# A change to a kernel

A Trainium2 kernel in Tile for eight cores. Each change is traced through the code before it is run; then its result is given, and at the end why.

## The inputs

From the reference program:

~~~python
D_MODEL = 1024
BATCH = 1
SEQ = 1024
DEPTH = 1
CHUNK = 64
LEFT_CHUNKS = 8
BAND = (LEFT_CHUNKS + 1) * CHUNK
ATT_HEADS = 8
ATT_HEAD_DIM = 64
ATT_WIDTH = ATT_HEADS * ATT_HEAD_DIM
MAX_REL = 128
LRU_WIDTH = D_MODEL
LRU_BLOCKS = 16
LRU_BLOCK = LRU_WIDTH // LRU_BLOCKS
CONV_WIDTH = 4
LRU_C = 8.0
D_FF = 2816
N_SUB = 3
EPS = 1e-6
PROJ_SIZES = (ATT_WIDTH, ATT_WIDTH, ATT_WIDTH, LRU_WIDTH, LRU_WIDTH, D_MODEL, D_MODEL)
PROJ_WIDTH = sum(PROJ_SIZES)
kernel_name = "hybrid_chunked_attn_rglru_macaron_block"
_drawn_inputs = setup_float32
def setup_float32(seed: int = 0) -> dict:
    key = jax.random.key(0)
    ks = jax.random.split(key, 24)
    L, D, F, W = DEPTH, D_MODEL, D_FF, LRU_WIDTH
    nrm = lambda k, shape, fan_in: jax.random.normal(k, shape, jnp.float32) * (fan_in ** -0.5)
    u = jax.random.uniform(ks[20], (L, W), jnp.float32, 0.9, 0.999)
    p = u ** (1.0 / LRU_C)
    lam = jnp.log(p) - jnp.log1p(-p)
    return {
        "x": jax.random.normal(ks[0], (BATCH, SEQ, D), jnp.float32),
        "c": jax.random.normal(ks[1], (BATCH, D), jnp.float32),
        "w_ada": nrm(ks[2], (L, D, N_SUB * 3 * D), D) * 0.5,
        "b_ada": 0.02 * jax.random.normal(ks[3], (L, N_SUB * 3 * D), jnp.float32),
        "norm_pre": 1.0 + 0.05 * jax.random.normal(ks[4], (L, N_SUB, D), jnp.float32),
        "norm_post": 1.0 + 0.05 * jax.random.normal(ks[5], (L, N_SUB, D), jnp.float32),
        "ffn1_w_gu": nrm(ks[6], (L, D, 2 * F), D),
        "ffn1_w_down": nrm(ks[7], (L, F, D), F),
        "w_in": nrm(ks[8], (L, D, PROJ_WIDTH), D),
        "rel_bias": 0.5 * jax.random.normal(ks[9], (L, ATT_HEADS, 2 * MAX_REL + 1), jnp.float32),
        "conv_w": nrm(ks[10], (L, CONV_WIDTH, W), CONV_WIDTH),
        "conv_b": 0.02 * jax.random.normal(ks[11], (L, W), jnp.float32),
        "lru_wa": nrm(ks[12], (L, LRU_BLOCKS, LRU_BLOCK, LRU_BLOCK), LRU_BLOCK),
        "lru_ba": 0.02 * jax.random.normal(ks[13], (L, W), jnp.float32),
        "lru_wx": nrm(ks[14], (L, LRU_BLOCKS, LRU_BLOCK, LRU_BLOCK), LRU_BLOCK),
        "lru_bx": 0.02 * jax.random.normal(ks[15], (L, W), jnp.float32),
        "lru_lambda": lam,
        "w_att_o": nrm(ks[16], (L, ATT_WIDTH, D), ATT_WIDTH),
        "w_rec_o": nrm(ks[17], (L, W, D), W),
        "w_out": nrm(ks[18], (L, D, D), D),
        "ffn2_w_gu": nrm(ks[19], (L, D, 2 * F), D),
        "ffn2_w_down": nrm(ks[21], (L, F, D), F),
    }
def setup_float32(seed=0):
    import zlib
    import numpy as np
    out = dict(_drawn_inputs(seed))
    spreads = {}
    factors = {'norm_post': 3.156, 'rel_bias': 3.193, 'conv_b': 3.043, 'lru_ba': 26.935, 'lru_bx': 8.0}
    for name, (base, spread) in spreads.items():
        noise = np.random.default_rng([zlib.crc32(name.encode()), seed]).standard_normal(out[name].shape)
        drawn = base * np.exp(spread * noise) if base else spread * noise
        out[name] = __import__('jax').numpy.asarray(drawn.astype(out[name].dtype))
    for name, factor in factors.items():
        out[name] = (out[name] * factor).astype(out[name].dtype)
    return out
def setup_inputs():
    return {k: jnp.asarray(v).astype(jnp.bfloat16) for k, v in setup_float32(0).items()}
~~~

## The kernel

This version passes the check below.

~~~python
import concourse.bass as bass
from concourse import mybir
from concourse.kernels.custom_comms.operand import DstId, get_peer_info, remote_transfer
from concourse.libnrt import PhysicalAddress, logical_to_physical_core_id
BF = mybir.dt.bfloat16
F32 = mybir.dt.float32
ACTF = mybir.ActivationFunctionType
ALU = mybir.AluOpType
AX = mybir.AxisListType
EIGHT = ("core_a", "core_b", "hbm")
D = 1024
DFF = 2816
FL = DFF // 8
EPS = 1e-6
NEG = -1.0e30
def input_shard_spec():
    return {
        "x": (None, EIGHT, None),
        "c": (None, EIGHT),
        "w_ada": (None, EIGHT, None),
        "rel_bias": (None, EIGHT, None),
        "conv_w": (None, None, EIGHT),
        "conv_b": (None, EIGHT),
        "lru_wa": (None, EIGHT, None, None),
        "lru_ba": (None, EIGHT),
        "lru_wx": (None, EIGHT, None, None),
        "lru_bx": (None, EIGHT),
        "lru_lambda": (None, EIGHT),
    }
def kernel(tc, ins, outs):
    nc = tc.nc
    out = outs[0]
    GROUP = [list(range(8))]
    pid = nc.sync.partition_id()
    from contextlib import ExitStack
    with ExitStack() as es:
        P = lambda name, bufs=1, **k: es.enter_context(tc.sbuf_pool(name=name, bufs=bufs, **k))
        dst = P("dst")
        cst = P("cst")
        wts = P("wts")
        reg = P("reg")
        work = P("work", 2)
        psum = es.enter_context(tc.psum_pool(name="mm", bufs=4))
        psum2 = es.enter_context(tc.psum_pool(name="mm2", bufs=2))
        es.enter_context(tc.manual_schedule(engines={mybir.EngineType.PE}))
        hta = dst.tile([128, 8, 8, 128], BF, name="hta")
        htb = dst.tile([128, 8, 8, 128], BF, name="htb")
        ract = dst.tile([128, 22, 128], BF, name="ract")
        rrec = dst.tile([128, 8, 128], BF, name="rrec")
        rg = dst.tile([128, 8, 256], BF, name="rg")
        ratt = dst.tile([128, 4, 128], BF, name="ratt")
        rmod0 = dst.tile([128, 8, 16], F32, name="rmod0")
        rmod1 = dst.tile([128, 8, 56], F32, name="rmod1")
        def after(dma, *insts):
            for i in insts:
                tc.add_manual_dep(dma.ins, i.ins.name, mybir.DependencyInfo(mybir.DependencyClass.Sync, mybir.DependencyReason.DATA),
                                  reason="load behind the exchange")
        def behind(inst, prev):
            tc.add_manual_dep(inst.ins, prev.ins.name, mybir.DependencyInfo(mybir.DependencyClass.NoSync, mybir.DependencyReason.DATA),
                              reason="issue order")
            return inst
        xb0 = cst.tile([128, 1024], BF, name="xb0")
        nc.sync.dma_start(out=xb0[:], in_=ins["x"][0])
        ccol = cst.tile([128, 1], BF, name="ccol")
        nc.sync.dma_start(out=ccol[:], in_=ins["c"][0].rearrange("(p o) -> p o", o=1))
        rb = cst.tile([1, 257], BF, name="rb")
        rflip = cst.tile([128, 2], BF, name="rflip")
        ada = wts.tile([128, 9216], BF, name="ada", tag="A")
        nc.sync.dma_start(out=ada[:, 0:2048], in_=ins["w_ada"][0][:, 0:2048])
        def load_gu(name):
            g = wts.tile([128, 8, FL], BF, name=name + "g", tag="wg")
            u = wts.tile([128, 8, FL], BF, name=name + "u", tag="wu")
            src = ins[name][0]
            d = nc.sync.dma_start(out=g[:], in_=src[:, bass.ds(pid * FL, FL)].rearrange("(k p) f -> p k f", p=128))
            second = lambda: nc.sync.dma_start(out=u[:], in_=src[:, bass.ds(pid * FL + DFF, FL)].rearrange("(k p) f -> p k f", p=128))
            return g, u, d, second
        wg1, wu1, _, load_u1 = load_gu("ffn1_w_gu")
        vrow = cst.tile([128, 128], BF, name="vrow")
        nc.sync.dma_start(out=vrow[0:72, :], in_=ins["b_ada"][0].rearrange("(j p) -> j p", p=128))
        nc.sync.dma_start(out=vrow[72:96, :], in_=ins["norm_pre"][0].rearrange("s (j p) -> (s j) p", p=128))
        nc.sync.dma_start(out=vrow[96:120, :], in_=ins["norm_post"][0].rearrange("s (j p) -> (s j) p", p=128))
        def load_down(name, *behind):
            t = reg.tile([128, 22, 1024], BF, name=name, offset=0)
            src = ins[name][0].rearrange("(R t q) d -> t R q d", t=22, q=16)
            for a in range(22):
                after(nc.sync.dma_start(out=t[:, a, :], in_=src[a]), *behind)
            return t
        vrow2 = cst.tile([8, 128], BF, name="vrow2")
        wina = wts.tile([128, 8, 384], BF, name="wina")
        winb = wts.tile([128, 8, 320], BF, name="winb")
        win = ins["w_in"][0]
        def load_win(dst_ap, base, n):
            d = nc.sync.dma_start(out=dst_ap, in_=win[:, bass.ds(pid * n + base, n)].rearrange("(k p) f -> p k f", p=128))
            after(d, lastac)
        def load_mixer():
            load_win(wina[:, :, 128:256], 1536, 128)
            load_win(wina[:, :, 0:64], 0, 64)
            load_win(wina[:, :, 64:128], 512, 64)
            load_win(wina[:, :, 256:384], 2560, 128)
            load_win(winb[:, :, 0:64], 1024, 64)
            load_win(winb[:, :, 64:192], 3584, 128)
            load_win(winb[:, :, 192:320], 4608, 128)
        ident = cst.tile([128, 128], BF, name="ident")
        anti = cst.tile([128, 128], BF, name="anti")
        halfi = cst.tile([128, 128], BF, name="halfi")
        ones = cst.tile([128, 128], BF, name="ones")
        nhalf = cst.tile([128, 1], F32, name="nhalf")
        warm = cst.tile([128, 1], F32, name="warm")
        nc.vector.memset(nhalf[:], -0.5)
        nc.scalar.activation(out=warm[:], in_=nhalf[:], func=ACTF.Silu)
        nc.vector.memset(ident[:], 0.0)
        nc.vector.memset(ones[:], 1.0)
        nc.vector.memset(anti[:], 0.0)
        nc.vector.memset(halfi[:], 0.0)
        for t, v, pat, base in ((ident, 1.0, -1, 0), (anti, 1.0, 1, -127), (halfi, 0.5, -1, 0)):
            nc.gpsimd.affine_select(out=t[:], in_=t[:], compare_op=ALU.not_equal, fill=v, base=base,
                                    pattern=[[pat, 128]], channel_multiplier=1)
        bh = cst.tile([128, 640], BF, name="bh")
        wab = cst.tile([128, 128], BF, name="wab")
        wxb = cst.tile([128, 128], BF, name="wxb")
        def load_small():
            nc.sync.dma_start(out=rflip[:], in_=ins["rel_bias"][0, 0, 0:256].rearrange("(a p) -> p a", p=128))
            nc.sync.dma_start(out=rb[:], in_=ins["rel_bias"][0])
            nc.sync.dma_start(out=vrow2[0:4, :], in_=ins["conv_w"][0])
            for i, n in enumerate(["conv_b", "lru_ba", "lru_bx", "lru_lambda"]):
                nc.sync.dma_start(out=vrow2[4 + i:5 + i, :], in_=ins[n][:, :])
            nc.gpsimd.memset(wab[:], 0.0)
            nc.gpsimd.memset(wxb[:], 0.0)
            for b in range(2):
                s = slice(64 * b, 64 * b + 64)
                nc.sync.dma_start(out=wab[s, s], in_=ins["lru_wa"][0, b])
                nc.sync.dma_start(out=wxb[s, s], in_=ins["lru_wx"][0, b])
        def position_bias():
            rrow = cst.tile([1, 768], BF, name="rrow")
            rr = nc.vector.tensor_copy(out=rrow[:, 0:512], in_=rb[:, 256:257].to_broadcast([1, 512]))
            behind(rr, last0[2])
            pfl = psum.tile([1, 256], F32, name="pfl", tag="mm")
            nc.tensor.matmul(pfl[:, 0:128], lhsT=rflip[:, 1:2], rhs=anti[:], start=True, stop=True)
            nc.tensor.matmul(pfl[:, 128:256], lhsT=rflip[:, 0:1], rhs=anti[:], start=True, stop=True)
            nc.vector.tensor_copy(out=rrow[:, 512:768], in_=pfl[:])
            rdram = nc.dram_tensor("rdram", [768], BF)
            nc.sync.dma_start(out=rdram[:].rearrange("(o n) -> o n", o=1), in_=rrow[:])
            hankel = bass.AP(tensor=rdram, offset=0, ap=[[1, 128], [1, 640]])
            nc.sync.dma_start(out=bh[:], in_=hankel)
        es.enter_context(tc.collective(
            replica_groups=GROUP,
            shared_outs=[hta[:], htb[:], ract[:], rrec[:], rg[:], ratt[:], rmod0[:], rmod1[:]],
            sems=28,
        ))
        cc = tc._current_collective
        semi = iter(cc.sems)
        def send(dst_ap, src_ap, acq, **kw):
            s = next(semi)
            inc = cc.remote_dma_broadcast_einops(dst_ap, src_ap, remote_sem=s, **kw)
            cc.wait_inc(s, inc, acquire=[acq])
        def rsqrt(ms):
            r = work.tile([128, 1], F32, name="rstd")
            nc.gpsimd.tensor_tensor(out=r[:], in0=ms, in1=nhalf[:], op=ALU.pow)
            return r
        PIECES = ((0, 1), (1, 3), (3, 6), (6, 8))
        def keep_warm(n):
            pw = psum2.tile([128, 512], F32, name="pw", tag="ps")
            for i in range(n):
                nc.tensor.matmul(pw[:], lhsT=ident[:], rhs=xb0[:, 0:512], start=True, stop=True)
        def transposes(srcs, scl, shf, hsrc, ht):
            last = []
            for n, (k0, k1) in enumerate(PIECES):
                pt = psum.tile([128, k1 - k0, 128], F32, name="ptn", tag="mm")
                for kk in range(k0, k1):
                    for i, (xs, dg) in enumerate(srcs):
                        nc.tensor.matmul(pt[:, kk - k0, :], lhsT=xs[:, kk * 128:(kk + 1) * 128], rhs=dg[:], start=(i == 0), stop=(i == len(srcs) - 1))
                if scl is None:
                    eng = nc.scalar.copy if n % 2 else nc.vector.tensor_copy
                    last.append(eng(out=hsrc[:, k0:k1, :], in_=pt[:]))
                else:
                    for kk in range(k0, k1):
                        o = hsrc[:, kk, :]
                        sc, sf = scl[:, kk:kk + 1], shf[:, kk:kk + 1]
                        if n % 2:
                            last.append(nc.scalar.activation(out=o, in_=pt[:, kk - k0, :], func=ACTF.Identity, scale=sc, bias=sf))
                        else:
                            last.append(nc.vector.tensor_scalar(out=o, in0=pt[:, kk - k0, :], scalar1=sc, scalar2=sf, op0=ALU.mult, op1=ALU.add))
                dv = ht[:, :, k0:k1, :]
                send(dv.rearrange("p r k t -> p r (k t)"), hsrc[:, k0:k1, :].rearrange("p k t -> p (k t)"), dv,
                     repeat="R p f -> S p R f")
            return last
        cact = cst.tile([128, 1], BF, name="cact")
        nc.scalar.activation(out=cact[:], in_=ccol[:], func=ACTF.Silu)
        hs0 = work.tile([128, 8, 128], BF, name="hs", tag="hs", bufs=1)
        junk = work.tile([128, 1024], BF, name="junk", tag="junk", bufs=1)
        ss0 = cst.tile([128, 1], F32, name="ss0")
        ss1 = cst.tile([128, 1], F32, name="ss1")
        nc.scalar.activation(out=junk[:, 0:512], in_=xb0[:, 0:512], func=ACTF.Square, accum_out=ss0[:])
        nc.vector.scalar_tensor_tensor(out=junk[:, 512:1024], in0=xb0[:, 512:1024], scalar=1.0, in1=xb0[:, 512:1024],
                                       op0=ALU.mult, op1=ALU.mult, accum_out=ss1[:])
        nc.vector.tensor_scalar_add(out=ss1[:], in0=ss1[:], scalar1=D * EPS)
        sxx = cst.tile([128, 1], F32, name="sxx0")
        nc.vector.tensor_scalar(out=sxx[:], in0=ss0[:], scalar1=ss1[:], scalar2=1.0 / D, op0=ALU.add, op1=ALU.mult)
        r0 = rsqrt(sxx[:])
        dg0 = work.tile([128, 128], BF, name="dgn")
        nc.vector.tensor_scalar_mul(out=dg0[:], in0=ident[:], scalar1=r0[:])
        def ada_piece(j0, j1, rm):
            n = j1 - j0
            pm = psum.tile([128, n], F32, name="pm", tag="mm")
            for j in range(n):
                nc.tensor.matmul(pm[:, j:j + 1], lhsT=ada[:, (j0 + j) * 128:(j0 + j + 1) * 128], rhs=cact[:], start=True, stop=True)
            sm = cst.tile([128, n], F32, name=f"sm{j0}")
            cp = nc.vector.tensor_copy(out=sm[:], in_=pm[:])
            send(rm[:], sm[:], rm[:], repeat="R p f -> S p R f")
            return cp
        smc = ada_piece(0, 16, rmod0)
        last0 = transposes([(xb0, dg0)], None, None, hs0, hta)
        after(load_u1(), *last0)
        mod = cst.tile([128, 72], F32, name="mod")
        scl0 = cst.tile([128, 8], F32, name="scl0")
        arrived = []
        def bulk1():
            d = nc.sync.dma_start(out=ada[:, 2048:9216], in_=ins["w_ada"][0][:, 2048:9216])
            after(d, *arrived)
            load_small()
            return load_down("ffn1_w_down", *arrived)
        wreco = wts.tile([128, 8, 1024], BF, name="wreco")
        watto = wts.tile([128, 4, 1024], BF, name="watto")
        pvec = psum.tile([128, 128], F32, name="pvec", tag="mm")
        nc.tensor.matmul(pvec[:, 0:120], lhsT=vrow[0:120, :], rhs=ident[0:120, 0:120], start=True, stop=True)
        vec = cst.tile([128, 128], F32, name="vec")
        nc.vector.tensor_copy(out=vec[:, 0:120], in_=pvec[:, 0:120])
        def mod_finish(j0, j1, rm):
            nc.vector.tensor_reduce(out=mod[:, j0:j1], in_=rm[:].rearrange("p r j -> p j r"), axis=AX.X, op=ALU.add)
            nc.vector.tensor_add(out=mod[:, j0:j1], in0=mod[:, j0:j1], in1=vec[:, j0:j1])
        scl = [scl0] + [cst.tile([128, 8], F32, name=f"scl{s}") for s in (1, 2)]
        gcol = [cst.tile([128, 8], F32, name=f"gcol{s}") for s in range(3)]
        grow = [cst.tile([128, 1024], BF, name=f"grow{s}") for s in range(3)]
        shf = [mod[:, 24 * s:24 * s + 8] for s in range(3)]
        def mk_scl(s):
            nc.vector.scalar_tensor_tensor(out=scl[s][:], in0=mod[:, 24 * s + 8:24 * s + 16], scalar=1.0,
                                           in1=vec[:, 72 + 8 * s:80 + 8 * s], op0=ALU.add, op1=ALU.mult)
        def mk_gate(s):
            nc.vector.scalar_tensor_tensor(out=gcol[s][:], in0=mod[:, 24 * s + 16:24 * s + 24], scalar=(0.5, 1.0, 0.5)[s],
                                           in1=vec[:, 96 + 8 * s:104 + 8 * s], op0=ALU.mult, op1=ALU.mult)
            dgg = work.tile([128, 8, 128], BF, name="dgg", tag="junk", bufs=1)
            nc.vector.tensor_tensor(out=dgg[:], in0=ident[:].unsqueeze(1).to_broadcast([128, 8, 128]),
                                    in1=gcol[s][:].unsqueeze(2).to_broadcast([128, 8, 128]), op=ALU.mult)
            pb = psum2.tile([128, 1024], F32, name="pb", tag="ps")
            for h in range(2):
                nc.tensor.matmul(pb[:, h * 512:(h + 1) * 512], lhsT=ones[:], rhs=dgg[:, 4 * h:4 * h + 4, :], start=True, stop=True)
            nc.scalar.copy(out=grow[s][:], in_=pb[:])
        mod_finish(0, 16, rmod0)
        mk_scl(0)
        for k in range(8):
                v = hta[:, :, k, :]
                i = nc.vector.tensor_scalar(out=v, in0=v, scalar1=scl[0][:, k:k + 1], scalar2=shf[0][:, k:k + 1], op0=ALU.mult, op1=ALU.add)
                if k == 0:
                    arrived.append(i)
        wd1 = bulk1()
        dcw = cst.tile([128, 4, 128], BF, name="dcw")
        hba = cst.tile([128, 2], F32, name="hba")
        sp = cst.tile([128, 1], F32, name="sp")
        ch = cst.tile([128, 1], F32, name="ch")
        nch = cst.tile([128, 1], F32, name="nch")
        def lru_vectors():
            pvec = psum.tile([128, 128], F32, name="pvec", tag="mm")
            nc.tensor.matmul(pvec[:, 0:8], lhsT=vrow2[:], rhs=ident[0:8, 0:8], start=True, stop=True)
            nc.vector.tensor_copy(out=vec[:, 120:128], in_=pvec[:, 0:8])
            for j in range(4):
                nc.vector.tensor_scalar_mul(out=dcw[:, j, :], in0=ident[:], scalar1=vec[:, 120 + j:121 + j])
            nc.vector.tensor_scalar_mul(out=hba[:], in0=vec[:, 125:127], scalar1=0.5)
            nc.scalar.activation(out=sp[:], in_=vec[:, 127:128], func=ACTF.Softplus, scale=-1.0)
            nc.vector.tensor_scalar_mul(out=ch[:], in0=sp[:], scalar1=-4.0)
            nc.vector.tensor_scalar_mul(out=nch[:], in0=sp[:], scalar1=2.0)
        TS = ((0, 8), (8, 16), (16, 22))
        def ffn_up(ht, wg, wu, hook=None, g_first=False):
            tiles = []
            def g_mm(i, ks):
                t0, t1 = TS[i]
                m = (t1 - t0) * 16
                if len(tiles) <= i:
                    tiles.append((m, [psum.tile([128, 512], F32, name="pg", tag="mm") for _ in range(2)]))
                for k in ks:
                    for h in range(2):
                        nc.tensor.matmul(tiles[i][1][h][0:m, :], lhsT=wg[:, k, t0 * 16:t1 * 16], rhs=ht[:, 4 * h:4 * h + 4, k, :], start=(k == 0), stop=(k == 7))
            def u_mm(i, ks, pu):
                t0, t1 = TS[i]
                m = (t1 - t0) * 16
                for k in ks:
                    for h in range(2):
                        nc.tensor.matmul(pu[0:m, h, :], lhsT=wu[:, k, t0 * 16:t1 * 16], rhs=ht[:, 4 * h:4 * h + 4, k, :], start=(k == 0), stop=(k == 7))
            if g_first:
                g_mm(0, range(8))
                g_mm(1, range(8))
            for i, (t0, t1) in enumerate(TS):
                if i == 2 and hook is not None:
                    hook()
                cs = slice(t0 * 16, t1 * 16)
                pu = psum2.tile([128, 2, 512], F32, name="pu", tag="ps")
                for k in range(8):
                    if not (g_first and i < 2):
                        g_mm(i, (k,))
                    u_mm(i, (k,), pu)
                m, pg = tiles[i]
                ac = work.tile([128, 1024], BF, name="ac")
                for h in range(2):
                    sg = work.tile([128, 512], BF, name="sg")
                    nc.scalar.activation(out=sg[0:m, :], in_=pg[h][0:m, :], func=ACTF.Silu)
                    la = nc.vector.tensor_tensor(out=ac[0:m, h * 512:(h + 1) * 512], in0=pu[0:m, h, :], in1=sg[0:m, :], op=ALU.mult)
                dv = ract[:, t0:t1, :]
                send(dv, ac[0:m].rearrange("p (s f) -> p s f", s=8), dv, rearrange="R (t q) S f -> S (R q) t f", sizes=dict(q=16))
            return la
        COLSF = (slice(0, 512), slice(512, 896), slice(896, 1024))
        COLSM = (slice(0, 512), slice(512, 768), slice(768, 1024))
        def out_tiles(cols):
            return [psum.tile([128, c.stop - c.start], F32, name="py", tag="mm") for c in cols]
        def ffn_down(wd, hook=None):
            py = out_tiles(COLSF)
            for i, (t0, t1, h) in enumerate(((0, 8, 0), (8, 16, 0), (0, 16, 1), (16, 22, 0), (16, 22, 1), (0, 22, 2))):
                for t in range(t0, t1):
                    nc.tensor.matmul(py[h][:], lhsT=ract[:, t, :], rhs=wd[:, t, COLSF[h]], start=(t == 0), stop=(t == 21))
                if hook is not None:
                    hook(i)
            return py
        def norm_chain(py, hcs, s, x_f, x_b, sxx, xname, final=False):
            ssy = work.tile([128, 3], F32, name="ssy", bufs=1)
            syy = work.tile([128, 3], F32, name="syy", bufs=1)
            sxy = work.tile([128, 3], F32, name="sxy", bufs=1)
            yg = work.tile([128, 1024], BF, name="yg", bufs=1)
            sy0 = work.tile([128, 1], F32, name="sy0", bufs=1)
            w = lambda h: hcs[h].stop - hcs[h].start
            dve, act = [], []
            def run(seq, inst):
                if seq:
                    behind(inst, seq[-1])
                seq.append(inst)
            def square(dst_t, src, h):
                junk = work.tile([128, 512], BF, name="junka", tag="junka")
                run(act, nc.scalar.activation(out=junk[:, 0:w(h)], in_=src, func=ACTF.Square, scale=1.0 / 32, accum_out=dst_t[:, h:h + 1]))
            def gated(h):
                run(dve, nc.vector.tensor_tensor(out=yg[:, hcs[h]], in0=py[h][:], in1=grow[s][:, hcs[h]], op=ALU.mult))
            def cross(h):
                junk = work.tile([128, 512], BF, name="junkv", tag="junkv")
                run(dve, nc.vector.scalar_tensor_tensor(out=junk[:, 0:w(h)], in0=yg[:, hcs[h]], scalar=2.0 / D, in1=x_b[:, hcs[h]],
                                                        op0=ALU.mult, op1=ALU.mult, accum_out=sxy[:, h:h + 1]))
            add = lambda o, i0, i1: run(dve, nc.vector.tensor_add(out=o, in0=i0, in1=i1))
            ms = work.tile([128, 1], F32, name="ms")
            for h in range(3):
                square(ssy, py[h][:], h)
                if h == 1:
                    if not final:
                        square(syy, yg[:, hcs[0]], 0)
                elif h == 2:
                    add(ms[:], sy0[:], ssy[:, 2:3])
                    r = rsqrt(ms[:])
                gated(h)
                if h == 0:
                    run(dve, nc.vector.tensor_scalar_add(out=sy0[:], in0=ssy[:, 0:1], scalar1=EPS))
                elif h == 1:
                    add(sy0[:], sy0[:], ssy[:, 1:2])
                if not final:
                    cross(h)
            if not final:
                for h in (1, 2):
                    square(syy, yg[:, hcs[h]], h)
                    add(sxy[:, 0:1], sxy[:, 0:1], sxy[:, h:h + 1])
                    add(syy[:, 0:1], syy[:, 0:1], syy[:, h:h + 1])
            if final:
                x3 = work.tile([128, 1024], BF, name=xname, tag="junk", bufs=1)
                for h in range(4):
                    hc = slice(h * 256, (h + 1) * 256)
                    nc.vector.scalar_tensor_tensor(out=x3[:, hc], in0=yg[:, hc], scalar=r[:], in1=x_f[:, hc], op0=ALU.mult, op1=ALU.add)
                return x3
            t1 = work.tile([128, 1], F32, name="t1", bufs=1)
            nc.vector.tensor_scalar(out=t1[:], in0=syy[:, 0:1], scalar1=r[:], scalar2=sxy[:, 0:1], op0=ALU.mult, op1=ALU.add)
            sxn = cst.tile([128, 1], F32, name="sx" + xname)
            nc.vector.tensor_scalar(out=sxn[:], in0=t1[:], scalar1=r[:], scalar2=sxx[:], op0=ALU.mult, op1=ALU.add)
            r2 = rsqrt(sxn[:])
            dga = work.tile([128, 128], BF, name="dgna")
            dgb = work.tile([128, 128], BF, name="dgnb")
            nc.vector.tensor_scalar(out=dga[:], in0=ident[:], scalar1=r[:], scalar2=r2[:], op0=ALU.mult, op1=ALU.mult)
            nc.scalar.activation(out=dgb[:], in_=ident[:], func=ACTF.Copy, scale=r2[:])
            return yg, r, [(yg, dga), (x_b, dgb)], sxn
        def mod_rest():
            ada_piece(16, 72, rmod1)
            lru_vectors()
            position_bias()
        def gates(i):
            if i in (1, 2):
                mk_gate(i - 1)
        lastac = ffn_up(hta, wg1, wu1, mod_rest, g_first=True)
        load_mixer()
        after(nc.sync.dma_start(out=watto[:], in_=ins["w_att_o"][0].rearrange("(p t) d -> p t d", t=4)), lastac)
        mod_finish(16, 72, rmod1)
        mk_scl(1)
        mk_scl(2)
        py1 = ffn_down(wd1, gates)
        wout = wts.tile([128, 8, 1024], BF, name="wout", tag="A")
        yg1, rr1, srcs, sxx1 = norm_chain(py1, COLSF, 0, xb0, xb0, sxx, "x1")
        keep_warm(12)
        hs1 = work.tile([128, 8, 128], BF, name="hs", tag="hs", bufs=1)
        last1 = transposes(srcs, scl[1], shf[1], hs1, htb)
        x1 = cst.tile([128, 1024], F32, name="x1")
        after(nc.scalar.activation(out=warm[:], in_=nhalf[:], func=ACTF.Gelu_apprx_tanh), *last1)
        i = nc.vector.scalar_tensor_tensor(out=x1[:], in0=yg1[:], scalar=rr1[:], in1=xb0[:], op0=ALU.mult, op1=ALU.add)
        after(i, *last1)
        x1b = work.tile([128, 1024], BF, name="xbf", bufs=1)
        nc.vector.tensor_copy(out=x1b[:], in_=x1[:])
        wg2, wu2, d, load_u2 = load_gu("ffn2_w_gu")
        d = (d, load_u2())
        d = (nc.sync.dma_start(out=wreco[:], in_=ins["w_rec_o"][0].rearrange("(k p) d -> p k d", p=128)),) + d + (
            nc.sync.dma_start(out=wout[:], in_=ins["w_out"][0].rearrange("(k p) d -> p k d", p=128)),)
        for i in d:
            after(i, *last1)
        for r, c in ((slice(64, 128), slice(576, 640)), (slice(0, 64), slice(0, 64))):
            after(nc.vector.memset(bh[r, c], NEG), *last1)
        off = [0]
        def rt(shape, dt, name, nbuf=1):
            sz = 1
            for v in shape[1:]:
                sz *= v
            sz *= 4 if dt == F32 else 2
            sz = -(-sz // 32) * 32
            t = [reg.tile(shape, dt, name=f"{name}{i}", offset=off[0] + i * sz) for i in range(nbuf)]
            off[0] += sz * nbuf
            assert off[0] <= 22 * 2048, off[0]
            return t[0] if nbuf == 1 else t
        xrp = rt([128, 1028], BF, "xrp")
        xc = rt([128, 1024], BF, "xc")
        tr = rt([128, 1024], F32, "tr")
        aa = rt([128, 1024], F32, "aa")
        ti = rt([128, 1024], BF, "ti")
        sq = rt([128, 1024], BF, "sq")
        bb = rt([128, 1024], BF, "bb")
        gy = rt([128, 1024], BF, "gy")
        rec = rt([128, 1024], BF, "rec")
        qk = rt([128, 1024], BF, "qk")
        kp = rt([128, 1024], BF, "kp")
        vv = rt([128, 8, 128], BF, "vv")
        gs = rt([128, 8, 256], BF, "gs")
        ats = rt([64, 8, 128], BF, "ats")
        pe = rt([128, 640], BF, "pe", 3)
        pT = rt([128, 5, 128], BF, "pT", 2)
        after(nc.vector.memset(xrp[:, 0:4], 0.0), *last1)
        after(nc.vector.memset(kp[64:128, :], 0.0), *last1)
        after(nc.vector.memset(vv[:, :, 64:128], 0.0), *last1)
        keep_warm(8)
        pxr = [psum.tile([128, 512], F32, name="pxr", tag="mm") for _ in range(2)]
        pqk = [psum.tile([128, 512], F32, name="pqk", tag="mm") for _ in range(2)]
        pyr = psum2.tile([128, 2, 512], F32, name="pyr", tag="ps")
        def proj(lo, pp, ks):
            for k in ks:
                for h in range(2):
                    nc.tensor.matmul(pp[h], lhsT=wina[:, k, lo:lo + 128], rhs=htb[:, 4 * h:4 * h + 4, k, :], start=(k == 0), stop=(k == 7))
        def conv(h):
            pc = psum.tile([128, 512], F32, name="pc", tag="mm")
            for j in range(4):
                nc.tensor.matmul(pc[:], lhsT=dcw[:, j, :], rhs=xrp[:, h * 512 + 1 + j:h * 512 + 513 + j], start=(j == 0), stop=(j == 3))
            nc.vector.tensor_scalar_add(out=xc[:, h * 512:(h + 1) * 512], in0=pc[:], scalar1=vec[:, 124:125])
        yr = (pyr[:, 0, :], pyr[:, 1, :])
        for k in range(8):
            proj(128, (pxr[0][:], pxr[1][:]), (k,))
            proj(0, (pqk[0][:], pqk[1][:]), (k,))
        nc.vector.tensor_copy(out=xrp[:, 4:516], in_=pxr[0][:])
        nc.scalar.copy(out=xrp[:, 516:1028], in_=pxr[1][:])
        proj(256, yr, (0, 1))
        conv(0)
        proj(256, yr, (2, 3))
        conv(1)
        for h in range(2):
            hs = slice(h * 512, (h + 1) * 512)
            nc.scalar.activation(out=qk[:, hs], in_=pqk[h][:], func=ACTF.Copy, scale=0.125)
            nc.vector.tensor_copy(out=kp[0:64, hs], in_=pqk[h][64:128, :])
        def gate_mm(h):
            hs = slice(h * 512, (h + 1) * 512)
            for w, o, b in ((wab, tr, 0), (wxb, ti, 1)):
                pr = psum.tile([128, 512], F32, name="pr", tag="mm")
                nc.tensor.matmul(pr[:], lhsT=w[:], rhs=xc[:, hs], start=True, stop=True)
                nc.scalar.activation(out=o[:, hs], in_=pr[:], func=ACTF.Tanh, scale=0.5, bias=hba[:, b:b + 1])
        proj(256, yr, (4, 5))
        gate_mm(0)
        proj(256, yr, (6, 7))
        gate_mm(1)
        gelu = nc.scalar.activation(out=gy[:], in_=pyr[:].rearrange("p h f -> p (h f)"), func=ACTF.Gelu_apprx_tanh)
        def vproj(R):
            pv = psum.tile([128, 320], F32, name="pv", tag="mm")
            for k in range(8):
                nc.tensor.matmul(pv[:], lhsT=htb[:, R, k, :], rhs=winb[:, k, :], start=(k == 0), stop=(k == 7))
            nc.vector.tensor_copy(out=vv[:, R, 0:64], in_=pv[:, 0:64].rearrange("p (q t) -> p t q", t=4))
            return nc.scalar.activation(out=gs[:, R, :], in_=pv[:, 64:320], func=ACTF.Tanh, scale=0.5)
        span = lambda R: (max(0, R - 4), R + 1 - max(0, R - 4))
        def scores(R):
            b0, nb = span(R)
            nk = nb * 128
            j0 = (b0 - (R - 4)) * 128
            ps = psum2.tile([128, 640], F32, name="ps", tag="ps")
            for a, b in ((0, min(nk, 512)), (512, nk)):
                if b <= a:
                    continue
                nc.tensor.matmul(ps[:, a:b], lhsT=qk[:, R * 128:(R + 1) * 128], rhs=kp[:, b0 * 128 + a:b0 * 128 + b], start=True, stop=False)
                nc.tensor.matmul(ps[:, a:b], lhsT=anti[:], rhs=bh[:, j0 + a:j0 + b], start=False, stop=True)
            nm = work.tile([128, 1], F32, name="nm")
            nc.vector.reduce_max(out=nm[:], in_=ps[:, 0:nk], axis=AX.X, negate=True)
            su = work.tile([128, 1], F32, name="su")
            ex = nc.scalar.activation(out=pe[R % 3][:, 0:nk], in_=ps[:, 0:nk], func=ACTF.Exp, bias=nm[:], accum_out=su[:])
            ri = work.tile([128, 1], F32, name="ri")
            nc.vector.reciprocal(out=ri[:], in_=su[:])
            dg = work.tile([128, 128], BF, name="dga", bufs=3)
            nc.vector.tensor_scalar_mul(out=dg[:], in0=ident[:], scalar1=ri[:])
            return dg, su, ex
        def ptrans(R, dg):
            b0, nb = span(R)
            for a, b in ((0, min(nb, 4)), (4, nb)):
                if b <= a:
                    continue
                ptp = psum.tile([128, 4, 128], F32, name="ptp", tag="mm")
                for kb in range(a, b):
                    nc.tensor.matmul(ptp[:, kb - a, :], lhsT=pe[R % 3][:, kb * 128:(kb + 1) * 128], rhs=dg[:], start=True, stop=True)
                if a == 0:
                    tail = nc.scalar.copy(out=pT[R % 2][:, a:b, :], in_=ptp[:, 0:b - a, :])
                else:
                    nc.vector.tensor_copy(out=pT[R % 2][:, a:b, :], in_=ptp[:, 0:b - a, :])
            return tail
        def pvmul(R):
            b0, nb = span(R)
            po = psum.tile([128, 128], F32, name="po", tag="mm")
            for kb in range(nb):
                nc.tensor.matmul(po[:], lhsT=vv[:, b0 + kb, :], rhs=pT[R % 2][:, kb, :], start=(kb == 0), stop=(kb == nb - 1))
            nc.vector.tensor_copy(out=ats[:, R, :], in_=po[0:64, :])
        dgs = {}
        dgs[0], _, ex0 = scores(0)
        vproj(0)
        t1 = vproj(1)
        dgs[1], _, ex1 = scores(1)
        nc.scalar.activation(out=bb[:], in_=tr[:], func=ACTF.Tanh, scale=nch[:], bias=nch[:])
        root = behind(behind(nc.scalar.activation(out=sq[:], in_=bb[:], func=ACTF.Sqrt, scale=0.25), t1), gelu)
        pre = behind(nc.scalar.activation(out=warm[:], in_=nhalf[:], func=ACTF.Exp), root)
        behind(ex0, pre)
        behind(ex1, pre)
        for R in (2, 3, 4):
            behind(vproj(R), ex1)
        behind(nc.scalar.activation(out=aa[:], in_=tr[:], func=ACTF.Exp, scale=ch[:], bias=ch[:]), ex1)
        for h in range(2):
            hs = slice(h * 512, (h + 1) * 512)
            nc.vector.scalar_tensor_tensor(out=xc[:, hs], in0=ti[:, hs], scalar=1.0, in1=xc[:, hs], op0=ALU.add, op1=ALU.mult)
            nc.gpsimd.tensor_tensor(out=xc[:, hs], in0=xc[:, hs], in1=sq[:, hs], op=ALU.mult)
        def rec_half(h):
            for k in range(8):
                nc.tensor.matmul(prec[:, h, :], lhsT=rrec[:, k, :], rhs=wreco[:, k, h * 512:(h + 1) * 512], start=(k == 0), stop=(k == 7))
        for R in range(8):
            if R + 2 < 8:
                dgs[R + 2], su7, _ = scores(R + 2)
            tail = ptrans(R, dgs[R])
            if R < 2:
                hs = slice(R * 512, (R + 1) * 512)
                nc.vector.scalar_tensor_tensor(out=bb[:, hs], in0=aa[:, hs], scalar=1.0, in1=xc[:, hs], op0=ALU.add, op1=ALU.mult)
                nc.vector.tensor_tensor_scan(out=tr[:, hs], data0=aa[:, hs], data1=bb[:, hs], initial=tr[:, 511:512] if R else 0.0, op0=ALU.mult, op1=ALU.add)
                nc.gpsimd.tensor_tensor(out=rec[:, hs], in0=tr[:, hs], in1=gy[:, hs], op=ALU.mult)
            if R == 2:
                send(rrec[:], rec[:].rearrange("p (s f) -> p s f", s=8), rrec[:], rearrange="R p S f -> S p R f")
            if R + 5 < 8:
                vproj(R + 5)
            if R == 3:
                send(rg[:], gs[:], rg[:], rearrange="R p S f -> S p R f")
            if R == 6:
                prec = psum2.tile([128, 2, 512], F32, name="prec", tag="ps")
            if R >= 6:
                rec_half(R - 6)
            if R >= 1:
                pvmul(R - 1)
        pvmul(7)
        send(ratt[:], ats[:], ratt[:], rearrange="R (t q) S f -> S (R q) t f", sizes=dict(q=16))
        behind(nc.scalar.activation(out=warm[:], in_=nhalf[:], func=ACTF.Silu), tail)
        m12 = [work.tile([128, 1024], BF, name=f"m{i}", bufs=1) for i in range(2)]
        g4 = lambda ap: ap.rearrange("p (r f) -> p r f", r=4)
        for h in range(2):
            nc.vector.scalar_tensor_tensor(out=g4(m12[0][:, h * 512:(h + 1) * 512]), in0=rg[:, 4 * h:4 * h + 4, 128:256], scalar=1.0,
                                           in1=g4(prec[:, h, :]), op0=ALU.add, op1=ALU.mult)
        mgT = work.tile([128, 8, 128], BF, name="mgT", bufs=1)
        for h in range(2):
            pa = psum.tile([128, 512], F32, name="pa", tag="mm")
            for t in range(4):
                nc.tensor.matmul(pa[:], lhsT=ratt[:, t, :], rhs=watto[:, t, h * 512:(h + 1) * 512], start=(t == 0), stop=(t == 3))
            nc.vector.scalar_tensor_tensor(out=g4(m12[1][:, h * 512:(h + 1) * 512]), in0=rg[:, 4 * h:4 * h + 4, 0:128], scalar=1.0,
                                           in1=g4(pa[:]), op0=ALU.add, op1=ALU.mult)
        for h in range(2):
            pt = psum.tile([128, 4, 128], F32, name="ptm", tag="mm")
            for k in range(4):
                kk = 4 * h + k
                for i in range(2):
                    nc.tensor.matmul(pt[:, k, :], lhsT=m12[i][:, kk * 128:(kk + 1) * 128], rhs=halfi[:], start=(i == 0), stop=(i == 1))
            nc.vector.tensor_copy(out=mgT[:, 4 * h:4 * h + 2, :], in_=pt[:, 0:2, :])
            nc.scalar.copy(out=mgT[:, 4 * h + 2:4 * h + 4, :], in_=pt[:, 2:4, :])
        py2 = out_tiles(COLSM)
        for h in range(3):
            for k in range(8):
                nc.tensor.matmul(py2[h][:], lhsT=mgT[:, k, :], rhs=wout[:, k, COLSM[h]], start=(k == 0), stop=(k == 7))
        yg2, rr2, srcs, sxx2 = norm_chain(py2, COLSM, 1, x1, x1b, sxx1, "x2")
        keep_warm(12)
        hs2 = work.tile([128, 8, 128], BF, name="hs", tag="hs", bufs=1)
        last2 = transposes(srcs, scl[2], shf[2], hs2, hta)
        x2 = cst.tile([128, 1024], F32, name="x2")
        after(nc.vector.scalar_tensor_tensor(out=x2[:], in0=yg2[:], scalar=rr2[:], in1=x1[:], op0=ALU.mult, op1=ALU.add), *last2)
        wd2 = load_down("ffn2_w_down", *last2)
        keep_warm(8)
        ffn_up(hta, wg2, wu2)
        py3 = ffn_down(wd2, lambda i: mk_gate(2) if i == 1 else None)
        x3 = norm_chain(py3, COLSF, 2, x2, None, None, "x3", final=True)
        nc.sync.dma_start(out=out[0, 0:128, :], in_=x3[:])
        ov = out[0].rearrange("(r p) d -> p r d", p=128)
        o3 = [htb[:, 2 * h:2 * h + 2].rearrange("p r k t -> p (r k t)").rearrange("p (r f) -> p r f", r=8) for h in range(4)]
        osem = [next(semi) for _ in range(4)]
        for arm in tc.SwitchCoreId([mybir.EngineType.Pool], n=512):
            rank = arm.logical % 8
            root = PhysicalAddress.from_phys(logical_to_physical_core_id(arm.logical - rank, arm.node_id_4), node_id=arm.node_id_4)
            for h in range(4 if rank else 0):
                cc.remote_dma_fused([remote_transfer(
                    dst_ids=[DstId(rid=root.rid, pnc=root.pnc)], dma_engine_mask=get_peer_info(arm.pa, root).peer_dma_mask,
                    remote_sem=osem[h].sem, src=x3[:, h * 256:(h + 1) * 256], dst=o3[h][:, rank, :])])
            if rank == 0:
                peers = [PhysicalAddress.from_phys(logical_to_physical_core_id(arm.logical + r, arm.node_id_4), node_id=arm.node_id_4) for r in range(1, 8)]
                inc = sum(bin(get_peer_info(p, root).peer_dma_mask).count("1") for p in peers)
                for h in range(4):
                    cc.wait_inc(osem[h], inc, acquire=[o3[h]])
        for h in range(4):
            nc.sync.dma_start(out=ov[:, 1:8, h * 256:(h + 1) * 256], in_=o3[h][:, 1:8])
~~~

## The check

Each version is built for the chip and then run in the instruction-level simulator with its race detector on. The run must end, and the outputs must be finite and agree with the reference within bounds. A version can fail by a data race, a semaphore race, a deadlock, NaN or inf, wrong values, a read of memory that it has not written, or a refusal by the build. The simulator fills memory that was never written with NaN and refuses most reads of bytes that still belong to an earlier tile. Tile gives a tile its slot at its first write; tiles of one tag take their slots in the order in which the code first writes them, while other ready work may be reordered; a deadlock over slots is found when the kernel is built.

## Change 1, to the kernel above

~~~diff
--- before.py
+++ after.py
@@ -459,9 +459,8 @@
             proj(0, (pqk[0][:], pqk[1][:]), (k,))
         nc.vector.tensor_copy(out=xrp[:, 4:516], in_=pxr[0][:])
         nc.scalar.copy(out=xrp[:, 516:1028], in_=pxr[1][:])
-        proj(256, yr, (0, 1))
+        proj(256, yr, (0,))
         conv(0)
-        proj(256, yr, (2, 3))
         conv(1)
         for h in range(2):
             hs = slice(h * 512, (h + 1) * 512)
@@ -473,10 +472,10 @@
                 pr = psum.tile([128, 512], F32, name="pr", tag="mm")
                 nc.tensor.matmul(pr[:], lhsT=w[:], rhs=xc[:, hs], start=True, stop=True)
                 nc.scalar.activation(out=o[:, hs], in_=pr[:], func=ACTF.Tanh, scale=0.5, bias=hba[:, b:b + 1])
-        proj(256, yr, (4, 5))
         gate_mm(0)
-        proj(256, yr, (6, 7))
+        proj(256, yr, (1,))
         gate_mm(1)
+        proj(256, yr, range(2, 8))
         gelu = nc.scalar.activation(out=gy[:], in_=pyr[:].rearrange("p h f -> p (h f)"), func=ACTF.Gelu_apprx_tanh)
         def vproj(R):
             pv = psum.tile([128, 320], F32, name="pv", tag="mm")
@@ -524,24 +523,24 @@
                 nc.tensor.matmul(po[:], lhsT=vv[:, b0 + kb, :], rhs=pT[R % 2][:, kb, :], start=(kb == 0), stop=(kb == nb - 1))
             nc.vector.tensor_copy(out=ats[:, R, :], in_=po[0:64, :])
         dgs = {}
+        tl = nc.scalar.activation(out=bb[:], in_=tr[:], func=ACTF.Tanh, scale=nch[:], bias=nch[:])
+        behind(gelu, tl)
+        root = behind(nc.scalar.activation(out=sq[:], in_=bb[:], func=ACTF.Sqrt, scale=0.25), gelu)
+        pre = behind(nc.scalar.activation(out=warm[:], in_=nhalf[:], func=ACTF.Exp), root)
         dgs[0], _, ex0 = scores(0)
-        vproj(0)
-        t1 = vproj(1)
+        v0 = vproj(0)
         dgs[1], _, ex1 = scores(1)
-        nc.scalar.activation(out=bb[:], in_=tr[:], func=ACTF.Tanh, scale=nch[:], bias=nch[:])
-        root = behind(behind(nc.scalar.activation(out=sq[:], in_=bb[:], func=ACTF.Sqrt, scale=0.25), t1), gelu)
-        pre = behind(nc.scalar.activation(out=warm[:], in_=nhalf[:], func=ACTF.Exp), root)
         behind(ex0, pre)
         behind(ex1, pre)
-        for R in (2, 3, 4):
-            behind(vproj(R), ex1)
+        for v in (v0, vproj(1), vproj(2)):
+            behind(v, ex1)
         behind(nc.scalar.activation(out=aa[:], in_=tr[:], func=ACTF.Exp, scale=ch[:], bias=ch[:]), ex1)
         for h in range(2):
             hs = slice(h * 512, (h + 1) * 512)
             nc.vector.scalar_tensor_tensor(out=xc[:, hs], in0=ti[:, hs], scalar=1.0, in1=xc[:, hs], op0=ALU.add, op1=ALU.mult)
             nc.gpsimd.tensor_tensor(out=xc[:, hs], in0=xc[:, hs], in1=sq[:, hs], op=ALU.mult)
-        def rec_half(h):
-            for k in range(8):
+        def rec_half(h, k0, k1):
+            for k in range(k0, k1):
                 nc.tensor.matmul(prec[:, h, :], lhsT=rrec[:, k, :], rhs=wreco[:, k, h * 512:(h + 1) * 512], start=(k == 0), stop=(k == 7))
         for R in range(8):
             if R + 2 < 8:
@@ -549,22 +548,24 @@
             tail = ptrans(R, dgs[R])
             if R < 2:
                 hs = slice(R * 512, (R + 1) * 512)
-                nc.vector.scalar_tensor_tensor(out=bb[:, hs], in0=aa[:, hs], scalar=1.0, in1=xc[:, hs], op0=ALU.add, op1=ALU.mult)
+                nc.gpsimd.tensor_tensor(out=tr[:, hs], in0=aa[:, hs], in1=xc[:, hs], op=ALU.mult)
+                nc.gpsimd.tensor_tensor(out=bb[:, hs], in0=tr[:, hs], in1=xc[:, hs], op=ALU.add)
                 nc.vector.tensor_tensor_scan(out=tr[:, hs], data0=aa[:, hs], data1=bb[:, hs], initial=tr[:, 511:512] if R else 0.0, op0=ALU.mult, op1=ALU.add)
                 nc.gpsimd.tensor_tensor(out=rec[:, hs], in0=tr[:, hs], in1=gy[:, hs], op=ALU.mult)
             if R == 2:
                 send(rrec[:], rec[:].rearrange("p (s f) -> p s f", s=8), rrec[:], rearrange="R p S f -> S p R f")
-            if R + 5 < 8:
-                vproj(R + 5)
+            if R + 3 < 8:
+                vproj(R + 3)
             if R == 3:
                 send(rg[:], gs[:], rg[:], rearrange="R p S f -> S p R f")
             if R == 6:
                 prec = psum2.tile([128, 2, 512], F32, name="prec", tag="ps")
             if R >= 6:
-                rec_half(R - 6)
+                rec_half(0, 4 * (R - 6), 4 * (R - 5))
             if R >= 1:
                 pvmul(R - 1)
         pvmul(7)
+        rec_half(1, 0, 8)
         send(ratt[:], ats[:], ratt[:], rearrange="R (t q) S f -> S (R q) t f", sizes=dict(q=16))
         behind(nc.scalar.activation(out=warm[:], in_=nhalf[:], func=ACTF.Silu), tail)
         m12 = [work.tile([128, 1024], BF, name=f"m{i}", bufs=1) for i in range(2)]
~~~

### Trace

1. The diff, hunk by hunk.
 - `proj(256, yr, ...)`: the k pieces of `pyr` (PSUM tag `ps`, two banks) become 0; then 1 between the `gate_mm` calls; then 2 to 7.
 - The Tanh writing `bb`, the Sqrt writing `sq` and the warm Exp move ahead of `scores(0)`. `gelu` is put behind `tl`.
 - `vproj` is called for 0, 1, 2 before the loop, in place of 0 to 4. All three are put behind `ex1`.
 - `rec_half` takes a k range.
 - `bb` is made by two GpSimd operations through `tr`, in place of one VectorE operation.
 - In the loop, `vproj(R + 5)` becomes `vproj(R + 3)`.
 - `rec_half` is called as (0, 0..4), (0, 4..8), and (1, 0..8) after `pvmul(7)`.

2. Does `yr` still get every k once? The pieces are 0, 1, 2..7, eight in total, with `start` at k=0 and `stop` at k=7. Each h has its own 2 KiB bank. `conv` and `gate_mm` write other tiles, so no foreign `first_mm` falls in those banks. The Trainium skill's page on PSUM makes the zero region one bank over the written quadrants, so the partial sums survive the interleaving.

3. Is there a slot cycle on tag `ps` (two slots)? `pyr` holds one and `scores(0)` takes the other. `scores(1)` needs the slot of `pyr`, which `gelu` frees. `gelu` waits for `tl`, and `tl` needs `tr` from the Tanh of `gate_mm`, whose matmuls precede the last `proj` on PE. `ex0` waits for `pre`, `root`, `gelu`, `tl`. None of these needs `scores(1)`, so the chain ends.

4. Is there a cycle on tag `mm` (four slots)? The `pv` of `vproj(0)` is held until its ScalarE Tanh, which waits for `ex1`. `ex1` needs only `scores(1)`, two matmuls into tag `ps`, and those stand behind `vproj(0)`'s matmuls on PE. Its `pv` can take a slot once an earlier `pr` has been read by a Tanh that does not depend on `ex1`. `vproj(1)` and `vproj(2)` then bring the held `pv` tiles to three of four. The next user, `ptp` of `ptrans(0)`, follows them on PE and needs `pe[0]` and `dgs[0]`. No PE instruction waits on a later one on PE.

5. Is the moved Tanh fed? It reads `tr` and `nch`. `gate_mm(0)` and `gate_mm(1)` write both halves of `tr`, and `lru_vectors` writes `nch`. `bb` is written whole by `tl`, then read by the Sqrt. That closes it.

6. The new GpSimd pair: `tr[:, hs] = aa * xc`, then `bb = tr + xc`. This equals `(aa + 1) * xc`, as before. All operands are in SBUF, at partition 0, with matching shapes. The old content of `tr` is needed by `tl` and by the Exp that writes `aa`; both are traced earlier, and `aa` is itself an input of the multiply. For R=1 the columns are 512..1023, and `initial=tr[:, 511:512]` was left by the first scan. The two consecutive GpSimd operations work on the same partitions per core, and the tracked read-after-write adds its dependency. The scan then overwrites `tr[:, hs]` after `bb` has been made.

7. `rec_half`: R=6 runs k 0..3 on half 0, R=7 runs k 4..7 on half 0, and after `pvmul(7)` half 1 runs 0..7. `prec` is first written at R=6, after `scores(7)` at R=5. Its two halves are separate banks. Each group gets one start and one stop, and `m12[0]` reads `prec` afterwards. This closes.

8. Does `pvmul` have its `vv` blocks? `pvmul(R - 1)` needs blocks up to R-1. By trip R, `vproj` has covered blocks up to R+3. At R=1, blocks 0..4 exist and block 0 is read. At R=4, block 7 is written and `pvmul(3)` reads up to 3. `pvmul(7)` reads 3..7. `vv` is complete in time.

9. Does `gs` have its blocks when it is sent? `vproj(R)` is the only writer of `gs`, by `out=gs[:, R, :]`. The loop trips are:
 - before the loop: blocks 0, 1, 2;
 - R=0: block 3;
 - R=1: block 4;
 - R=2: block 5;
 - R=3: block 6, then `send(rg[:], gs[:], rg[:], ...)`;
 - R=4: block 7.
 Before the change, trips 0, 1, 2 wrote 5, 6, 7, so the send found all eight. Now the send reads the whole `gs[:]` with block 7 not yet written.

10. Can ordering rescue block 7? The send is traced first, so its read has no producer for `gs[:, 7, :]`. The later Tanh of `vproj(7)` is a write after that read, and the tracked dependency makes it wait for the send. It never comes first.

11. Which bytes does the send read? The offsets in `reg` run: `xrp` 2056 rounded to 2080, `xc` to 4128, `tr` to 8224, `aa` to 12320, then `ti`, `sq`, `bb`, `gy`, `rec`, `qk`, `kp` at 2048 each to 26656, and `vv` to 28704. `gs` covers 28704..32800, and its block 7 covers 32288..32800. `wd1` covers 0..45056 of the same pool. Nothing else writes those 512 bytes per partition after `wd1`, so they still hold rows of `ffn1_w_down`. The check refuses most reads of bytes that still belong to an earlier tile.

12. Would anything fail before that? Steps 2 to 8 leave no cycle and no unordered access. The semaphores from `semi` are still taken in the order `rrec`, `rg`, `ratt`. If the read were let through, destination core 7 would not be the one hit: with `R p S f -> S p R f`, index 7 of `gs` is the block sent to core 7, so that core would gate with weights in place of tanh values. The first clause of that sentence is wrong: core 7 is exactly the receiver that gets the stale block. Wrong values would be the fallback, after the refused read.

13. Forecast: the riskiest changed place is the move from `vproj(R + 5)` to `vproj(R + 3)` beside an unmoved `if R == 3: send(rg...)`. On every schedule the send reads `gs[:, 7, :]` before its only write, over bytes left by `wd1`. A refused stale read is expected.

Verdict before the run: it reads memory that it has not written, or goes out of bounds (chance of passing: 3 in 100).

### Result

The version read memory that it had not written, or went out of bounds.

~~~text
concourse.bass_interp.WorkerFailure: Worker process crashed during simulation: 1 (exit code 1), 2 (exit code 1), 3 (exit code 1), 4 (exit code 1), 5 (exit code 1), 6 (exit code 1), 7 (exit code 1), 8 (exit code 1)
Worker 1 raised RuntimeError: Attempt to read data for sbuf tensor gs0_731 (id: 114) accessed memory that's potentially conflicting with
- ffn1_w_down_274 (line 83, id: 56)
(The other workers' errors are in this exception's `raised`, and on stderr.)
~~~

## Trying a fix

Steps 9 to 11 found this fault. In the message, gs0_731 is the tile `gs`, read by the send of trip 3 before `vproj(7)` in trip 4 has written block 7, and ffn1_w_down_274 is `wd1`, the earlier tile on those bytes. The send has to follow `vproj(7)`.

~~~diff
--- before.py
+++ after.py
@@ -557,5 +557,5 @@
             if R + 3 < 8:
                 vproj(R + 3)
-            if R == 3:
+            if R == 4:
                 send(rg[:], gs[:], rg[:], rearrange="R p S f -> S p R f")
             if R == 6:
~~~

Trip 4 calls `vproj(R + 3)`, which is `vproj(7)`, just before the send, so all eight blocks of `gs` have a writer traced ahead of the read. The semaphores are still drawn in the order `rrec`, `rg`, `ratt`. No tile, byte or slot is added, and `rg` is first read after the loop. What remains is a second fault that the stopped run hid, in the new GpSimd pair or the split `rec_half`; their recount finds none. Chance of passing: 93 in 100.

The patched version passed the check.

The run confirms that sending `gs` on trip 4, behind `vproj(7)`, clears the refused read and that no further fault shows in the check; the patched version was not run on a chip. This cures the fault, since all eight blocks are written before they are read. It adds only the order that the data needs: the send of `rg` gives up its place ahead of `vproj(7)`. The rest of change 1 stays.

## Why change 1 failed

A send of a whole buffer must be traced after the write of its last block, because a read is ordered only behind writes traced before it. The rule comes from the code and the message. Before the change, `vproj(R + 5)` wrote block 7 on trip 2, one trip ahead of `if R == 3:`. A chip would be harmed too: by the code, core 7 would gate with down-projection weights (not run).

The trace in hindsight. The forecast was right. Step 9 decided it by counting the blocks, and steps 10 and 11 followed it to the stale bytes; the offsets 28704, 32288, 32800 and 45056 recount correctly.

Step 4 is false in "`ex1` needs only `scores(1)`": `behind(ex1, pre)` also holds it for `pre`, and through it `root`, `gelu` and `tl`. The chain still ends, because those need only work that stands before `scores(1)` on PE.

Step 12 is false in "destination core 7 would not be the one hit"; core 7 is the receiver of block 7, as the step itself then says.

The patched version keeps the new order on both tags, the GpSimd pair and the split `rec_half`. Its pass bears out what steps 2 to 8 conclude for the simulator; it settles nothing about a chip.

To carry over. When a change delays the calls that fill a buffer block by block in an unrolled loop, recount on which trip the last block is written, and compare it with the trip of every read or send that covers that block, above all those whose condition did not move.
